# A change to a kernel

A Trainium2 kernel in Tile. Each change is traced through the code before it is run; then its result is given, and at the end why.

## The inputs

From the reference program:

~~~python
D_MODEL = 1024
BATCH = 1
SEQ = 512
DEPTH = 1
GRID_W = 64
CTX_LEN = 256
D_CONV = 1024
CONV_WIDTH = 31
N_HEADS = 8
QK_NOPE = 128
QK_ROPE = 64
V_DIM = 128
Q_LORA = 384
KV_LORA = 256
ROPE_THETA = 10000.0
Q_BLOCK = 128
ATTN_SCALE = (QK_NOPE + QK_ROPE) ** -0.5
D_FF = ((8 * D_MODEL // 3 + 255) // 256) * 256
EPS = 1e-6
_OFF_Q = 2 * D_CONV
_OFF_KV = _OFF_Q + Q_LORA
_OFF_KR = _OFF_KV + KV_LORA
_OFF_GATE = _OFF_KR + QK_ROPE
D_IN = _OFF_GATE + 2 * D_MODEL
kernel_name = "hybrid_conformer_mla_dit_block"
_first_inputs = setup_inputs
_narrow_inputs = setup_inputs
~~~

The reference program's inputs, by name, type and shape:

~~~text
x: float32 [1, 512, 1024]
c: float32 [1, 1024]
ctx: float32 [1, 256, 1024]
c_ctx: float32 [1024]
w_mod: float32 [1, 1024, 6144]
b_mod: float32 [1, 6144]
g_mix: float32 [1, 1024]
g_ffn: float32 [1, 1024]
w_in: float32 [1, 1024, 4800]
g_q: float32 [1, 384]
g_kv: float32 [1, 256]
w_uq: float32 [1, 384, 1536]
w_ukv: float32 [1, 256, 2048]
w_o_mla: float32 [1, 1024, 1024]
w_dw: float32 [1, 31, 1024]
b_dw: float32 [1, 1024]
ln_g: float32 [1, 1024]
ln_b: float32 [1, 1024]
w_pw: float32 [1, 1024, 1024]
w_out: float32 [1, 1024, 1024]
w_13: float32 [1, 1024, 5632]
w_2: float32 [1, 2816, 1024]
g_final: float32 [1024]
~~~

## The kernel

This version passes the check below.

~~~python
import itertools
from contextlib import ExitStack, contextmanager
import numpy as np
import concourse.bass as bass
import concourse.tile as tile
from concourse import mybir
from concourse._compat import with_exitstack
F32 = mybir.dt.float32
F32R = mybir.dt.float32r
AF = mybir.ActivationFunctionType
ALU = mybir.AluOpType
AX = mybir.AxisListType
ET = mybir.EngineType
PSUM = bass.MemoryType.PSUM
P = 128
D = 1024
KD = D // P
S = 512
C = 256
H = 8
TAPS = 31
PAD = TAPS // 2
FF = 2816
KF = FF // P
EPS = 1e-6
WB = 512
NB0 = 2
NB1 = 7
W_BUFS = 6
MODS = (3, 3, 3)
MCOLS = (2, 4, 7)
UPAD = 544
UW = 520
HW = 258
WARM = (34,)
EARLY = 3
DV = (0, 2, 5)
STAPS, PTAPS, KTAPS = 1, 2, 1
GATES = {6: (0,), 7: (1, 2)}
SCALE = (128 + 64) ** -0.5
VEC = {}
_off = 0
for _n, _w in (("cs", 16), ("b_mod", 48), ("g_mix", 8), ("g_ffn", 8), ("g_q", 3), ("g_kv", 2),
               ("b_dw", 8), ("ln_g", 8), ("ln_b", 8), ("g_final", 8)):
    VEC[_n] = (_off, _off + _w)
    _off += _w
NVEC = _off
@with_exitstack
def block_kernel(ctx: ExitStack, tc: tile.TileContext, I, out):
    nc = tc.nc
    pe, act, dve, pool, sp = nc.tensor, nc.scalar, nc.vector, nc.gpsimd, nc.sync
    cp = ctx.enter_context(tc.tile_pool(name="cp", bufs=1))
    wp = ctx.enter_context(tc.tile_pool(name="wp", bufs=3))
    ap = ctx.enter_context(tc.tile_pool(name="ap", bufs=58))
    tp = ctx.enter_context(tc.tile_pool(name="tp", bufs=3))
    sm = ctx.enter_context(tc.tile_pool(name="sm", bufs=4))
    bp = ctx.enter_context(tc.tile_pool(name="bp", bufs=4))
    pp = ctx.enter_context(tc.tile_pool(name="pp", bufs=1, space=PSUM))
    dp = ctx.enter_context(tc.tile_pool(name="dp", bufs=1, space=bass.MemoryType.DRAM))
    spill = [dp.tile([P, S], F32, name=f"spill{i}") for i in range(EARLY)]
    gate_ws = [None] * EARLY
    count = [0]
    def nm(s):
        count[0] += 1
        return f"{s}{count[0]}"
    @contextmanager
    def later(offset):
        tc.cur_priority += offset
        yield
        tc.cur_priority -= offset
    def slot(dt=F32, n=512):
        return ap.tile([P, n], dt, tag="act", name=nm("a"))
    def temp(n=512, dt=F32):
        return tp.tile([P, n], dt, tag="tmp", name=nm("t"))
    def small(n, tag="sm"):
        return sm.tile([P, n], F32, tag=f"{tag}{n}", name=nm("s"))
    def pair():
        return (bp.tile([P, 512], F32R, tag="ph", name=nm("ph"), bufs=3),
                bp.tile([P, 512], F32R, tag="pl", name=nm("pl"), bufs=3))
    def split_scaled(src, hi, lo):
        act.activation(hi, src, AF.Copy, scale=SCALE)
        dve.scalar_tensor_tensor(out=lo, in0=src, scalar=SCALE, in1=hi.bitcast(F32), op0=ALU.mult, op1=ALU.subtract)
    def split(src, hi, lo):
        act.copy(hi, src)
        dve.tensor_tensor(out=lo, in0=src, in1=hi.bitcast(F32), op=ALU.subtract)
    def load_w(src, n=1024):
        raw = wp.tile([P, n], F32, tag="wr", name=nm("wr"))
        sp.dma_start(out=raw, in_=src)
        return raw
    def w_slots(n):
        return tuple([wp.tile([P, WB], F32R, tag=t, name=nm(t), bufs=W_BUFS)[:, 0:min(WB, n - a)] for a in range(0, n, WB)]
                     for t in ("wh", "wl"))
    def wc(tiles, o, n=P):
        return tiles[o // WB][:, o % WB:o % WB + n]
    def w_hi(w, raw):
        for i, h in enumerate(w[0]):
            act.copy(h, raw[:, i * WB:i * WB + h.shape[-1]])
    def w_lo(w, raw, eng=None):
        for i, (h, l) in enumerate(zip(*w)):
            (eng or dve).tensor_tensor(out=l, in0=raw[:, i * WB:i * WB + h.shape[-1]], in1=h.bitcast(F32), op=ALU.subtract)
    def split_w(raw, n=1024, eng=None):
        w = w_slots(n)
        w_hi(w, raw)
        w_lo(w, raw, eng)
        return w
    def wtile(src, n=1024):
        return split_w(load_w(src, n), n)
    def mm3(ps, wh, wl, ah, al, first, last):
        pe.matmul(ps, lhsT=wh, rhs=ah, start=first, stop=False)
        pe.matmul(ps, lhsT=wh, rhs=al, start=False, stop=False)
        pe.matmul(ps, lhsT=wl, rhs=ah, start=False, stop=last)
    def gemm(ps, w, acts, sl=slice(None)):
        wh, wl = w
        n = len(acts)
        for k, (ah, al) in enumerate(acts):
            mm3(ps, wc(wh, k * P), wc(wl, k * P), ah[:, sl], al[:, sl], k == 0, k == n - 1)
    vec = cp.tile([P, NVEC], F32, name="vec")
    wd = cp.tile([P, len(DV), 32], F32, name="wd")
    sp.dma_start(out=vec, in_=I["vec"])
    sp.dma_start(out=wd, in_=I["w_dwc"])
    cst = cp.tile([P, 1152], F32, name="cst")
    ident, cos_t, sin_t = cst[:, 0:128], cst[:, 128:640], cst[:, 640:1152]
    stackr = cp.tile([P, 512], F32R, name="stackr")
    def v(name, i=None, n=1):
        a, b = VEC[name]
        return vec[:, a:b] if i is None else vec[:, a + i:a + i + n]
    ones = cp.tile([P, P], F32, name="ones")
    dve.memset(ones, 1.0)
    mhalf = cp.tile([P, 4], F32, name="mhalf")
    dve.memset(mhalf, -0.5)
    sc = cp.tile([P, 16], F32, name="sc")
    act.activation(sc, vec[:, 0:16], AF.Silu)
    bm1 = cp.tile([P, 16], F32, name="bm1")
    dve.tensor_scalar(out=bm1[:, 0:8], in0=v("b_mod", 8, 8), scalar1=1.0, scalar2=None, op0=ALU.add)
    dve.tensor_scalar(out=bm1[:, 8:16], in0=v("b_mod", 32, 8), scalar1=1.0, scalar2=None, op0=ALU.add)
    modc = cp.tile([P, 32], F32, name="modc")
    def rstd_cols(ps, n, nb):
        var = small(nb, "var")
        dve.tensor_scalar(out=var, in0=ps, scalar1=1.0 / n, scalar2=EPS, op0=ALU.mult, op1=ALU.add)
        r = small(nb, "rst")
        pool.tensor_tensor(out=r, in0=var, in1=mhalf[:, 0:nb], op=ALU.pow)
        return r
    def spread(r, nb, psp):
        dg = temp(nb * P)
        dve.tensor_tensor(
            out=dg.rearrange("p (b j) -> p b j", b=nb),
            in0=ident.unsqueeze(1).to_broadcast([P, nb, P]),
            in1=r.unsqueeze(2).to_broadcast([P, nb, P]), op=ALU.mult)
        bc = psp(nb * P)
        pe.matmul(bc, lhsT=ones, rhs=dg, start=True, stop=True)
        return bc
    def colsum(ps, sq, nb, first, last):
        for b in range(nb):
            pe.matmul(ps[:, b:b + 1], lhsT=sq[:, b * P:(b + 1) * P], rhs=ones[:, 0:1],
                      start=first and b == 0, stop=last and b == nb - 1)
    def ps_x(n=512):
        return pp.tile([P, 512], F32, tag="x", name=nm("px"), bufs=4)[:, 0:n]
    def ps_s():
        return pp.tile([P, 1024], F32, tag="s", name=nm("ps"), bufs=2)
    hx = [(slot(F32R), slot(F32R)) for _ in range(KD)]
    def wide():
        return bp.tile([P, 768], F32, tag="p", name=nm("p"))
    def mod_steps(c, after, acc):
        acc += [slot(), slot()]
        for kc in range(8):
            for e in range(2):
                md = wide()[:, 0:512]
                dve.tensor_copy(out=md[:, 0:1], in_=after[:, 0:1])
                sp.dma_start(out=md, in_=I["w_mod25"][c, kc, :, e * 512:e * 512 + 512])
                if kc:
                    dve.scalar_tensor_tensor(out=acc[e], in0=md, scalar=sc[:, 2 * kc:2 * kc + 1], in1=acc[e], op0=ALU.mult, op1=ALU.add)
                else:
                    dve.tensor_scalar(out=acc[e], in0=md, scalar1=sc[:, 2 * kc:2 * kc + 1], scalar2=None, op0=ALU.mult)
                yield
    def mod_chunk(c, after):
        acc = []
        pump(mod_steps(c, after, acc), 99)
        return acc
    def mod_cols(c, acc):
        ps = ps_x(8)
        for i in range(8):
            pe.matmul(ps[:, i:i + 1], lhsT=acc[i // 4][:, (i % 4) * P:(i % 4 + 1) * P], rhs=ones[:, 0:1], start=True, stop=True)
        col = modc[:, c * 8:c * 8 + 8]
        dve.tensor_tensor(out=col, in0=ps, in1=bm1[:, 8:16] if c == 2 else v("b_mod", 16 + c * 8, 8), op=ALU.add)
        if c == 0:
            dve.tensor_scalar(out=col, in0=col, scalar1=0.5, scalar2=None, op0=ALU.mult)
        elif c == 2:
            dve.tensor_tensor(out=col, in0=col, in1=v("g_ffn", 0, 8), op=ALU.mult)
    xs, mods, wq, hcs = [], [], [], []
    def md_tile():
        return bp.tile([P, 2 * UW], F32, tag="ur", name=nm("md"), bufs=4)[:, 0:D]
    def pads(tag):
        return bp.tile([P, 2, UPAD], F32R, tag=tag, name=nm(tag), bufs=1)
    def row_tile(j):
        t = pads(("u", "y")[j]).bitcast(F32).rearrange("p a b -> p (a b)")[:, 0:D]
        sp.dma_start(out=t, in_=I["crow"][:, j * D:j * D + D])
        return t
    def load_md(k):
        t = md_tile()
        sp.dma_start(out=t, in_=I["w_mod1"][k])
        return t
    def load_mod(k):
        t = [slot() for _ in range(2)]
        for j in range(2):
            sp.dma_start(out=t[j], in_=I["w_mod0"][k, :, 512 * j:512 * j + 512])
        mods.append((t, load_md(k)))
        t = wide()[:, 0:384]
        sp.dma_start(out=t, in_=I["w_kv"][k])
        wq.append(t)
    ab = ps_s()
    accx = [ab[:, 0:512], ab[:, 512:1024], ps_x()]
    tiny = ps_x
    def row_dot(md, row, col):
        dve.scalar_tensor_tensor(out=md, in0=md, scalar=1.0, in1=row, op0=ALU.mult, op1=ALU.mult, accum_out=col)
    mod_s = cp.tile([P, 32], F32, name="mod_s")
    def shift_dots(k):
        ps = tiny(2)
        for kc in range(8):
            pe.matmul(ps, lhsT=mods[k][0][kc // 4][:, (kc % 4) * P:(kc % 4 + 1) * P], rhs=sc[:, 2 * kc:2 * kc + 2],
                      start=kc == 0, stop=kc == 7)
        act.copy(mod_s[:, 2 * k:2 * k + 2], ps)
    def scale_dot(k):
        row_dot(mods[k][1], crow, mod_s[:, 16 + k:17 + k])
    def warm(n):
        ps = tiny(P)
        for _ in range(n):
            pe.matmul(ps, lhsT=ones, rhs=ones, start=True, stop=True)
    def shift_scale(k):
        ss = small(2, "ss")
        act.activation(ss[:, 0:1], mod_s[:, 2 * k:2 * k + 1], AF.Identity, bias=v("b_mod", k))
        dve.tensor_scalar(out=ss[:, 1:2], in0=mod_s[:, 16 + k:17 + k], scalar1=bm1[:, k:k + 1], scalar2=v("g_mix", k),
                          op0=ALU.add, op1=ALU.mult)
        return ss
    def pump(it, n):
        for _ in range(n):
            if next(it, it) is it:
                break
    kva, qa, kvac, cw = [], [], [], []
    conv, o_t = [None] * KD, [None] * H
    def mm_steps(ps, w, acts):
        wh, wl = w
        n = len(acts)
        for k, (ah, al) in enumerate(acts):
            a_, b_ = wc(wh, k * P), wc(wl, k * P)
            for i, (l, r) in enumerate(((a_, ah), (a_, al), (b_, ah))):
                pe.matmul(ps, lhsT=l, rhs=r, start=k == 0 and i == 0, stop=k == n - 1 and i == 2)
                yield
    def conv_steps(i, wg=None, wa=None):
        u = None if i in DV else pads("u")
        yield u
        ps = ps_x()
        yield from mm_steps(ps, wg() if wg else wtile(I["w_in"][3 + KD + i]), hx)
        sg = temp()
        act.activation(sg, ps, AF.Tanh, scale=0.5)
        ps = ps_x()
        yield from mm_steps(ps, wa() if wa else wtile(I["w_in"][3 + i]), hx)
        if i in DV:
            if not ys:
                ys.append(pads("y").bitcast(F32))
            u = ys[0][:, DV.index(i) % 2]
            if DV.index(i) < 2:
                pool.memset(u[:, 0:PAD], 0.0)
                pool.memset(u[:, PAD + S:], 0.0)
            dve.scalar_tensor_tensor(out=sg, in0=sg, scalar=1.0, in1=ps, op0=ALU.add, op1=ALU.mult)
            act.activation(u[:, PAD:PAD + S], sg, AF.Copy, scale=0.5)
            line.append(dve_taps(i, u))
            return
        pool.memset(u[:, :, 0:PAD].bitcast(F32), 0.0)
        pool.memset(u[:, :, PAD + S:].bitcast(F32), 0.0)
        dve.scalar_tensor_tensor(out=sg, in0=sg, scalar=1.0, in1=ps, op0=ALU.add, op1=ALU.mult)
        split(sg, u[:, 0, PAD:PAD + S], u[:, 1, PAD:PAD + S])
    ys, line = [], []
    def dve_taps(i, u):
        n = DV.index(i)
        a = slot()
        conv[i] = a
        for t in range(TAPS):
            w = wd[:, n, t:t + 1]
            if t == 0:
                dve.tensor_scalar(out=a, in0=u[:, 0:S], scalar1=w, scalar2=v("b_dw", i), op0=ALU.mult, op1=ALU.add)
            else:
                dve.scalar_tensor_tensor(out=a, in0=u[:, t:t + S], scalar=w, in1=a, op0=ALU.mult, op1=ALU.add)
            yield
    def taps(n):
        for _ in range(n):
            while line and next(line[0], line) is line:
                line.pop(0)
    def tap_rows(u, g):
        ur = bp.tile([P, 2, UW], F32R, tag="ur", name=nm("ur"), bufs=4)
        for s_ in range(4):
            pool.dma_start(out=ur[32 * s_:32 * s_ + 32].bitcast(F32), in_=u[32 * g:32 * g + 32, :, 8 * s_:8 * s_ + UW].bitcast(F32))
        return ur
    def tap_group(w, ur, g, parts):
        ps = ps_s()
        for q in range(2):
            dst = ps[:, q * 512:q * 512 + HW]
            for m in range(2):
                o = (2 * g + m) * P
                x = 4 * m + HW * q
                mm3(dst, wc(w[0], o), wc(w[1], o), ur[:, 0, x:x + HW], ur[:, 1, x:x + HW], m == 0, m == 1)
        e = bp.tile([P, 2 * HW], F32, tag="e", name=nm("e"), bufs=2)
        act.activation(e.rearrange("p (q n) -> p q n", q=2), ps.rearrange("p (q n) -> p q n", q=2)[:, :, 0:HW], AF.Copy, scale=0.5)
        for j in range(4):
            pool.dma_start(out=parts[j][32 * g:32 * g + 32, :], in_=e[32 * j:32 * j + 32, j:j + S])
    def tap_sum(i, parts):
        a = parts[0]
        conv[i] = a
        dve.scalar_tensor_tensor(out=a, in0=parts[1], scalar=v("b_dw", i), in1=a, op0=ALU.add, op1=ALU.add)
        for t in parts[2:]:
            dve.tensor_tensor(out=a, in0=a, in1=t, op=ALU.add)
    def evac(ps, n=512):
        h, l = slot(F32R), slot(F32R)
        split(ps, h, l)
        return h, l
    vt = {}
    def prep_v(wh, wl, g):
        tiles = []
        for j in range(3):
            ps = ps_x()
            for b in range(2):
                tb = 2 * j + b
                for k in range(2):
                    ah, al = kva[k] if tb < 4 else kvac[k]
                    o = (tb if tb < 4 else tb - 4) * P
                    dst = ps[:, b * 256:(b + 1) * 256]
                    rh, rl = wc(wh, k * 256, 256), wc(wl, k * 256, 256)
                    pe.matmul(dst, lhsT=ah[:, o:o + P], rhs=rh, start=k == 0, stop=False)
                    pe.matmul(dst, lhsT=ah[:, o:o + P], rhs=rl, start=False, stop=False)
                    pe.matmul(dst, lhsT=al[:, o:o + P], rhs=rh, start=False, stop=k == 1)
            tiles.append(evac(ps))
        vt[g] = tiles
    kt = {}
    def prep_kx(wh, wl, base):
        ps = ps_x()
        for k in range(2):
            o = base + k * P
            mm3(ps, wc(wh, o), wc(wl, o), kva[k][0], kva[k][1], k == 0, k == 1)
        return evac(ps)
    def prep_kc(wh, wl, base, h, kx):
        ps = ps_x(C)
        for k in range(2):
            o = base + k * P
            mm3(ps, wc(wh, o), wc(wl, o), kvac[k][0], kvac[k][1], k == 0, k == 1)
        kc = slot(F32R)
        split(ps, kc[:, 0:C], kc[:, C:2 * C])
        kt[h] = (kx, (kc[:, 0:C], kc[:, C:2 * C]))
    qn, qs = {}, {}
    def prep_qn(wh, wl, h):
        ps = ps_x()
        for k in range(3):
            mm3(ps, wc(wh, k * P), wc(wl, k * P), qa[k][0], qa[k][1], k == 0, k == 2)
        qn[h] = slot(F32R), slot(F32R)
        split_scaled(ps, *qn[h])
    def prep_qr(wh, wl):
        ps = ps_x()
        for k in range(3):
            o = 384 + k * P
            mm3(ps, wc(wh, o), wc(wl, o), qa[k][0], qa[k][1], k == 0, k == 2)
        return rope_split(rope_ts(ps))
    def rope_ts(ps):
        ts = []
        for tab in (cos_t, sin_t):
            t = temp()
            dve.tensor_tensor(out=t, in0=ps, in1=tab, op=ALU.mult)
            ts.append(t)
        return ts
    def rope_split(ts):
        o = []
        for t in ts:
            o.append(pair())
            split(t, *o[-1])
        return o
    def rope_sum(ps, terms, e):
        for i, hl in enumerate(terms):
            o = (2 * e + i) * P
            for j, x in enumerate(hl):
                pe.matmul(ps, lhsT=stackr[:, o:o + P], rhs=x, start=i + j == 0, stop=i + j == 2)
    def stack_q(h, terms):
        ps = ps_x()
        rope_sum(ps, terms, h % 2)
        t = slot(F32R)
        act.activation(t, ps, AF.Copy, scale=SCALE)
        dve.scalar_tensor_tensor(out=t[64:128, :], in0=ps[64:128, :], scalar=SCALE, in1=t[64:128, :].bitcast(F32),
                                 op0=ALU.mult, op1=ALU.subtract)
        qs[h] = t
    def prep(h):
        o = h % 2 * D
        n = 640 if o else D
        w = wtile(I["w_uq"][h // 2, :, o:o + n], n)
        if o:
            prep_qn(*w, h)
            kx = prep_kx(*w, n - 256)
            prep_kc(*w, n - 256, h, kx)
            return
        terms = prep_qr(*w)
        prep_qn(*w, h)
        kx = prep_kx(*w, n - 256)
        prep_kc(*w, n - 256, h, kx)
        stack_q(h, terms)
        prep_v(*wtile(I["w_uv"][h // 2], 512), h // 2)
        stack_q(h + 1, terms)
    def scores(h, qb):
        qh, ql = qn[h]
        (kxh, kxl), (kch, kcl) = kt[h]
        s = ps_s()
        q0 = qb * P
        for i, (l, rx_, rc_) in enumerate((
                (qh, kxh, kch), (qh, kxl, kcl), (ql, kxh, kch),
                (qs[h], krh, krc[:, 0:C]), (qs[h], krl, krc[:, C:2 * C]))):
            pe.matmul(s[:, 0:512], lhsT=l[:, q0:q0 + P], rhs=rx_, start=i == 0, stop=i == 4)
            pe.matmul(s[:, 512:768], lhsT=l[:, q0:q0 + P], rhs=rc_, start=i == 0, stop=i == 4)
        nmx = small(1, "nmx")
        dve.reduce_max(nmx, s[:, 0:768], axis=AX.X, negate=True)
        p = wide()
        den = small(1, "den")
        act.activation(p, s[:, 0:768], AF.Exp, bias=nmx, accum_out=den)
        r = small(1, "r")
        dve.reciprocal(r, den)
        act.activation(p, p, AF.Copy, scale=r)
        return p
    def attend(h, ps_, i, urs):
        g, e = h // 2, h % 2
        po = ps_x()
        if urs:
            w = wtile(I["w_dwx"][i])
            parts = [slot() for _ in range(4)]
        for kb in range(6):
            pt = ps_x()
            for qb in range(4):
                pe.transpose(pt[:, qb * P:(qb + 1) * P], ps_[qb][:, kb * P:(kb + 1) * P], ident)
            ph, pl = pair()
            split(pt, ph, pl)
            vh, vl = vt[g][kb // 2]
            o = (kb % 2) * 256 + e * P
            mm3(po, vh[:, o:o + P], vl[:, o:o + P], ph, pl, kb == 0, kb == 5)
            if urs and 1 <= kb <= 4:
                tap_group(w, urs[kb - 1], kb - 1, parts)
            taps(KTAPS)
        a = slot()
        act.copy(a, po)
        o_t[h] = a
        return (i, parts) if urs else None
    def gate_steps(i):
        ps = ps_x()
        yield from mm_steps(ps, gate_ws[i], hx)
        t = slot()
        act.activation(t, ps, AF.Tanh, scale=0.5)
        pool.dma_start(out=spill[i], in_=t)
    def gate_w(i, after=None):
        raw = wp.tile([P, D], F32, tag="wr", name=nm("wr"))
        if after is not None:
            act.copy(raw[:, 0:1], after[:, 0:1])
        sp.dma_start(out=raw, in_=I["w_in"][i])
        return split_w(raw)
    def gate(i, after=None, w=None):
        w = w or gate_w(i, after)
        ps = ps_x()
        gemm(ps, w, hx)
        t = slot()
        act.activation(t, ps, AF.Tanh, scale=0.5)
        return t
    sg_mla = [None] * KD
    def gate_mla(i, after=None, w=None):
        sg_mla[i] = gate(19 + KD + i, after, w)
    with tc.manual_schedule(engines={ET.PE, ET.DVE, ET.Activation, ET.Pool, ET.SP}):
        for k in range(KD):
            t = slot()
            sp.dma_start(out=t, in_=I["xT"][:, k, :])
            xs.append(t)
        crow = row_tile(0)
        sp.dma_start(out=ident, in_=I["cst"][:, 0:128])
        for k in range(4):
            load_mod(k)
        ssq = slot()
        for k in range(KD):
            sq = ssq if k == 0 else temp()
            act.activation(sq, xs[k], AF.Square)
            if k:
                dve.tensor_tensor(out=ssq, in0=ssq, in1=sq, op=ALU.add)
        act.activation(crow, crow, AF.Silu)
        warm(WARM[0])
        st = tiny(4)
        colsum(st, ssq, 4, True, True)
        r = rstd_cols(st, D, 4)
        shift_dots(0)
        w = w_slots(384)
        w_hi(w, wq[0])
        bc = spread(r, 4, tiny)
        scale_dot(0)
        ss = shift_scale(0)
        rx = slot()
        for k in range(KD):
            nxt = k + 1 < KD
            if k + 4 < KD:
                load_mod(k + 4)
            if k == 4:
                WS = [(I["w_qa"][j], D) for j in range(3)] + [(I["w_in"][3 + o], D) for o in (KD, 0, KD + 1, 1)]
                WS += [(I["w_in"][19 + KD - EARLY + i], D) for i in range(EARLY)] + [(I["w_in"][1], D), (I["w_in"][2], D)]
                WS += [(I["w_uq"][0, :, 0:D], D), (I["w_in"][0], D), (I["w_uv"][0], 512)]
                raws, ws, loaded = [load_w(*w_) for w_ in WS[:3]], [], [3]
                sp.dma_start(out=cst[:, 128:1152], in_=I["cst"][:, 128:1152])
                ccrow = row_tile(1)
                mats = slot()
                sp.dma_start(out=mats, in_=I["cst"][:, 1152:1664])
                cs = [slot() for _ in range(4)]
                for j in range(4):
                    sp.dma_start(out=cs[j], in_=I["ctxT"][:, j, :])
                ctxs = [cs[i // 2][:, (i % 2) * C:(i % 2) * C + C] for i in range(KD)]
            hh, hl = hx[k]
            t = temp()
            dve.scalar_tensor_tensor(out=t, in0=xs[k], scalar=ss[:, 1:2], in1=rx if k else bc, op0=ALU.mult, op1=ALU.mult)
            act.activation(hh, t, AF.Identity, bias=ss[:, 0:1])
            if k == 0:
                act.copy(rx, bc)
                w_lo(w, wq[0])
            if nxt:
                shift_dots(k + 1)
                scale_dot(k + 1)
            dve.scalar_tensor_tensor(out=hl, in0=t, scalar=ss[:, 0:1], in1=hh.bitcast(F32), op0=ALU.add, op1=ALU.subtract)
            for j in range(3):
                pe.matmul(accx[j], lhsT=wc(w[0], j * P), rhs=hh, start=k == 0, stop=False)
            if nxt:
                w2 = w_slots(384)
                w_hi(w2, wq[k + 1])
                ss = shift_scale(k + 1)
                w_lo(w2, wq[k + 1])
            for j in range(3):
                pe.matmul(accx[j], lhsT=wc(w[1], j * P), rhs=hh, start=False, stop=False)
            for j in range(3):
                pe.matmul(accx[j], lhsT=wc(w[0], j * P), rhs=hl, start=False, stop=k == KD - 1)
            if nxt:
                w = w2
            if k == KD - 2:
                mds = [load_md(j) for j in range(4)]
            if k == KD - 1:
                ws.append(split_w(raws.pop(0)))
                raws.append(load_w(*WS[3]))
                loaded[0] = 4
        def squares(srcs, n):
            o = []
            for p_ in srcs:
                sq = slot(n=n)
                act.activation(sq, p_, AF.Square)
                o.append(sq)
            return o
        def added(o):
            for sq in o[1:]:
                dve.tensor_tensor(out=o[0], in0=o[0], in1=sq, op=ALU.add)
            return o[0]
        def diag(r, n):
            dg = slot(n=n)
            dve.tensor_tensor(
                out=dg.rearrange("p (b j) -> p b j", b=n // P),
                in0=ident.unsqueeze(1).to_broadcast([P, n // P, P]),
                in1=r.unsqueeze(2).to_broadcast([P, n // P, P]), op=ALU.mult)
            return dg
        def bcast(dg, n):
            bc = tiny(n)
            pe.matmul(bc, lhsT=ones, rhs=dg, start=True, stop=True)
            o = slot(n=n)
            act.copy(o, bc)
            return o
        def latent_t(srcs, g, bc, dst, n):
            ts = []
            for i, s_ in enumerate(srcs):
                t = slot(n=n)
                dve.scalar_tensor_tensor(out=t, in0=s_, scalar=v(g, i), in1=bc, op0=ALU.mult, op1=ALU.mult)
                act.copy(dst[i][0], t)
                ts.append(t)
            return ts
        def latent_lo(ts, dst):
            for i, t in enumerate(ts):
                dve.tensor_tensor(out=dst[i][1], in0=t, in1=dst[i][0].bitcast(F32), op=ALU.subtract)
        for n_, lst in ((2, kva), (3, qa)):
            for _ in range(n_):
                lst.append((slot(F32R), slot(F32R)))
        krh, krl = slot(F32R), slot(F32R)
        krc = slot(F32R)
        for _ in range(2):
            h_ = slot(F32R)
            kvac.append((h_[:, 0:C], h_[:, C:2 * C]))
        def fill():
            for j in range(3):
                yield from mm_steps(accq[j], ws[j], hx)
            for i in range(2):
                it = conv_steps(i, lambda: ws[3 + 2 * i], lambda: ws[4 + 2 * i])
                us.append(next(it))
                yield from it
            for i in range(EARLY):
                gate_ws[i] = ws[7 + i]
                yield from gate_steps(i)
        def nxt_w(n=1):
            for _ in range(n):
                ws.append(split_w(raws.pop(0), WS[len(ws)][1]))
                if loaded[0] < len(WS):
                    raws.append(load_w(*WS[loaded[0]]))
                    loaded[0] += 1
        def dot():
            k = len(done)
            done.append(k)
            row_dot(mds[k], ccrow, mod_s[:, 24 + k:25 + k])
            if k + 4 < KD:
                mds.append(load_md(k + 4))
        done, us = [], []
        F = fill()
        misc = tiny()
        st_kv, st_q, st_c, st_c2 = misc[:, 0:4], misc[:, 4:8], misc[:, 8:10], misc[:, 10:12]
        ab = ps_s()
        accq = [ab[:, 0:512], ab[:, 512:1024], ps_x()]
        kq = added(squares(accx[0:2], S))
        pump(F, 9)
        colsum(st_kv, kq, 4, True, True)
        r_kv = rstd_cols(st_kv, 256, 4)
        tk = rope_ts(accx[2])
        nxt_w()
        tk = rope_split(tk)
        dg_kv = diag(r_kv, S)
        pump(F, 14)
        bc_kv = bcast(dg_kv, S)
        act.copy(stackr, mats)
        pump(F, 9)
        qq = squares(accq[0:1], S)
        rope_sum(accx[2], tk, 0)
        tkv = latent_t(accx[0:2], "g_kv", bc_kv, kva, S)
        act.copy(krh, accx[2])
        nxt_w()
        latent_lo(tkv, kva)
        dve.tensor_tensor(out=krl, in0=accx[2], in1=krh.bitcast(F32), op=ALU.subtract)
        pump(F, 18)
        qq += squares(accq[1:2], S)
        dve.tensor_tensor(out=qq[0], in0=qq[0], in1=qq[1], op=ALU.add)
        act.activation(ccrow, ccrow, AF.Silu)
        cq = squares(ctxs, C)
        nxt_w()
        dot()
        pump(F, 23)
        qq += squares(accq[2:3], S)
        q2 = slot()
        act.copy(q2, accq[2])
        dve.tensor_tensor(out=qq[0], in0=qq[0], in1=qq[2], op=ALU.add)
        nxt_w()
        dot()
        pump(F, 6)
        for i, sq in enumerate(cq):
            colsum(st_c, sq, 2, i == 0, i == KD - 1)
        r_c = rstd_cols(st_c, D, 2)
        dg_c = diag(r_c, C)
        pump(F, 4)
        colsum(st_q, qq[0], 4, True, True)
        r_q = rstd_cols(st_q, 384, 4)
        dot()
        dg_q = diag(r_q, S)
        pump(F, 14)
        bc_q = bcast(dg_q, S)
        tq = latent_t([accq[0], accq[1], q2], "g_q", bc_q, qa, S)
        nxt_w()
        latent_lo(tq, qa)
        dot()
        pump(F, 10)
        rc = bcast(dg_c, C)
        dot()
        nxt_w()
        dot()
        dot()
        dot()
        pump(F, 14)
        ssc = cp.tile([P, 16], F32, name="ssc")
        dve.tensor_tensor(out=ssc[:, 0:8], in0=mod_s[:, 0:16].rearrange("p (k e) -> p k e", e=2)[:, :, 1], in1=v("b_mod", 0, 8), op=ALU.add)
        dve.tensor_tensor(out=ssc[:, 8:16], in0=mod_s[:, 24:32], in1=bm1[:, 0:8], op=ALU.add)
        dve.tensor_tensor(out=ssc[:, 8:16], in0=ssc[:, 8:16], in1=v("g_mix", 0, 8), op=ALU.mult)
        nxt_w()
        pump(F, 24)
        ts = []
        for k in range(KD + 1):
            if k < KD:
                t = temp(C)
                dve.scalar_tensor_tensor(out=t, in0=ctxs[k], scalar=ssc[:, 8 + k:9 + k], in1=rc, op0=ALU.mult, op1=ALU.mult)
                hc = slot(F32R)
                hcs.append((hc[:, 0:C], hc[:, C:2 * C]))
                act.activation(hcs[k][0], t, AF.Identity, bias=ssc[:, k:k + 1])
                ts.append(t)
            if k:
                dve.scalar_tensor_tensor(out=hcs[k - 1][1], in0=ts[k - 1], scalar=ssc[:, k - 1:k], in1=hcs[k - 1][0].bitcast(F32),
                                         op0=ALU.add, op1=ALU.subtract)
            if k in (2, 5):
                nxt_w()
            if k:
                pump(F, 6)
        nxt_w()
        pump(F, 12)
        nxt_w()
        pump(F, 12)
        pkv = ps_x()
        gemm(pkv[:, 0:C], ws[10], hcs)
        pump(F, 12)
        gemm(pkv[:, C:2 * C], ws[11], hcs)
        kq = squares([pkv[:, 0:C], pkv[:, C:2 * C]], C)
        nxt_w()
        wu = ws[12]
        kq = added(kq)
        pump(F, 99)
        colsum(st_c2, kq, 2, True, True)
        r_c2 = rstd_cols(st_c2, 256, 2)
        terms = prep_qr(*wu)
        dg_c = diag(r_c2, C)
        nxt_w()
        prep_qn(*wu, 0)
        bc_c = bcast(dg_c, C)
        pkr = ps_x(C)
        gemm(pkr, ws[13], hcs)
        latent_lo(latent_t([pkv[:, 0:C], pkv[:, C:2 * C]], "g_kv", bc_c, kvac, C), kvac)
        nxt_w()
        split(pkr, krc[:, 0:C], krc[:, C:2 * C])
        stack_q(0, terms)
        kx = prep_kx(*wu, 768)
        stack_q(1, terms)
        prep_kc(*wu, 768, 0, kx)
        prep_v(*ws[14], 0)
    parts, wait = None, None
    cur = (1, us[1])
    for h in range(H):
        i, u = cur or (None, None)
        urs = [tap_rows(u, g) for g in range(4)] if cur else None
        pr = []
        it = conv_steps(h + 2) if h < 6 else iter(())
        u = next(it, None)
        cur = (h + 2, u) if h < 6 and h + 2 not in DV else None
        for qb in range(4):
            pr.append(scores(h, qb))
            taps(STAPS)
            if qb == 1:
                pump(it, 24)
        pump(it, 99)
        if parts:
            tap_sum(*parts)
        if h + 1 < H:
            prep(h + 1)
            taps(PTAPS)
        for j in GATES.get(h, ()):
            gate_mla(j, o_t[max(h - 2, 0)] if h > 1 else None)
        parts = attend(h, pr, i, urs)
    if parts:
        tap_sum(*parts)
    taps(99)
    for i in range(sum(len(g) for g in GATES.values()), KD):
        gate_mla(i, o_t[6])
    if True:
        maccs = [[], [], []]
        mods_it = itertools.chain(*(mod_steps(i, o_t[7], maccs[i]) for i in range(3)))
        tot = slot()
        for i in range(1, KD):
            dve.tensor_tensor(out=tot, in0=conv[0] if i == 1 else tot, in1=conv[i], op=ALU.add)
        sg_conv = [gate(19 + i, o_t[6]) for i in range(2)]
        mean = ps_x()
        pe.matmul(mean, lhsT=ones, rhs=tot, start=True, stop=True)
        ssq = slot()
        for i in range(KD):
            dve.scalar_tensor_tensor(out=conv[i], in0=mean, scalar=-1.0 / D, in1=conv[i], op0=ALU.mult, op1=ALU.add)
            sq = temp() if i else ssq
            act.activation(sq, conv[i], AF.Square)
            if i:
                dve.tensor_tensor(out=ssq, in0=ssq, in1=sq, op=ALU.add)
        for i in range(2, 7 - EARLY):
            sg_conv.append(gate(19 + i, o_t[6]))
            pump(mods_it, MODS[0])
        st = ps_x(4)
        colsum(st, ssq, 4, True, True)
        sg_conv.append(gate(19 + 7 - EARLY, o_t[6]))
        for i in range(EARLY):
            t = slot()
            act.copy(t[:, 0:1], o_t[6][:, 0:1])
            sp.dma_start(out=t, in_=spill[i])
            sg_conv.append(t)
        oa = []
        for h in range(H):
            a, b = slot(F32R), slot(F32R)
            split(o_t[h], a, b)
            oa.append((a, b))
        bc = spread(rstd_cols(st, D, 4), 4, ps_x)
        yc = []
        for i in range(KD):
            dve.tensor_tensor(out=conv[i], in0=conv[i], in1=bc, op=ALU.mult)
            t = temp()
            act.activation(t, conv[i], AF.Silu, bias=v("ln_b", i), scale=v("ln_g", i))
            a, b = slot(F32R), slot(F32R)
            split(t, a, b)
            yc.append((a, b))
        m1 = []
        for i in range(KD):
            w = wtile(I["w_o"][i])
            ps = ps_x()
            gemm(ps, w, oa)
            dve.scalar_tensor_tensor(out=sg_mla[i], in0=sg_mla[i], scalar=1.0, in1=ps, op0=ALU.add, op1=ALU.mult)
            m1.append(sg_mla[i])
            pump(mods_it, MODS[1])
        mg = []
        for i in range(KD):
            w = wtile(I["w_pw"][i])
            ps = ps_x()
            gemm(ps, w, yc)
            t = sg_conv[i]
            dve.scalar_tensor_tensor(out=t, in0=t, scalar=1.0, in1=ps, op0=ALU.add, op1=ALU.mult)
            dve.tensor_tensor(out=t, in0=t, in1=m1[i], op=ALU.add)
            a, b = slot(F32R), slot(F32R)
            split(t, a, b)
            mg.append((a, b))
            pump(mods_it, MODS[2])
            if i in MCOLS:
                mod_cols(MCOLS.index(i), maccs[MCOLS.index(i)])
        HALF = (slice(0, 256), slice(256, 512))
        x2 = []
        sq2 = slot()
        ssqs = [sq2[:, 0:256], sq2[:, 256:512]]
        def out_tile(i, ps, sl, hf):
            dve.scalar_tensor_tensor(out=x2[i][:, sl], in0=ps, scalar=modc[:, i:i + 1], in1=x2[i][:, sl], op0=ALU.mult, op1=ALU.add)
            for q in hf:
                sq = temp(256)
                act.activation(sq, x2[i][:, HALF[q]], AF.Square)
                if i == 0:
                    dve.tensor_copy(out=ssqs[q], in_=sq)
                else:
                    dve.tensor_tensor(out=ssqs[q], in0=ssqs[q], in1=sq, op=ALU.add)
        for i in range(KD):
            t = slot() if i < 5 else bp.tile([P, 2 * UW], F32, tag="ur", name=nm("x2"), bufs=4)[:, 0:S]
            act.copy(t[:, 0:1], m1[0][:, 0:1])
            sp.dma_start(out=t, in_=I["xT"][:, i, :])
            x2.append(t)
        for i in range(5):
            ps = ps_x()
            gemm(ps, wtile(I["w_out"][i]), mg)
            out_tile(i, ps, slice(0, 512), (0, 1))
        wo = {i: wtile(I["w_out"][i]) for i in (5, 6, 7)}
        hx2 = [(slot(F32R), slot(F32R)) for _ in range(KD)]
        gt = []
        def glu(pa, pb):
            a = temp()
            act.activation(a, pa, AF.Silu)
            t = temp()
            dve.tensor_tensor(out=t, in0=pb, in1=a, op=ALU.mult)
            h, l = pair() if len(gt) >= KF - 3 else (slot(F32R), slot(F32R))
            split(t, h, l)
            gt.append((h, l))
        def half(i, q, hooks={}):
            ps = ps_x(256)
            wh, wl = wo[i]
            for k in range(KD):
                if k in hooks:
                    hooks[k]()
                mm3(ps, wc(wh, k * P), wc(wl, k * P), mg[k][0][:, HALF[q]], mg[k][1][:, HALF[q]], k == 0, k == KD - 1)
            return ps
        def half_out(i, q, ps):
            sl = HALF[q]
            dve.scalar_tensor_tensor(out=x2[i][:, sl], in0=ps, scalar=modc[:, i:i + 1], in1=x2[i][:, sl], op0=ALU.mult, op1=ALU.add)
            sq = temp(256)
            act.activation(sq, x2[i][:, sl], AF.Square)
            if i < 7:
                dve.tensor_tensor(out=ssqs[q], in0=ssqs[q], in1=sq, op=ALU.add)
            return sq
        st, bcs, dgs, sq7 = [None, None], [None, None], [None, None], [None, None]
        def n_part(q):
            st[q] = ps_x(2)
            colsum(st[q], ssqs[q], 2, True, False)
        def n_sum(q):
            colsum(st[q], sq7[q], 2, False, True)
        def n_diag(q, r):
            dgs[q] = temp(256)
            dve.tensor_tensor(
                out=dgs[q].rearrange("p (b j) -> p b j", b=2),
                in0=ident.unsqueeze(1).to_broadcast([P, 2, P]),
                in1=r.unsqueeze(2).to_broadcast([P, 2, P]), op=ALU.mult)
        def n_bcast(q):
            bcs[q] = ps_x(256)
            pe.matmul(bcs[q], lhsT=ones, rhs=dgs[q], start=True, stop=True)
        pend = []
        def n_lo():
            if pend:
                q, k, t = pend.pop()
                hh, hl = hx2[k]
                dve.scalar_tensor_tensor(out=hl[:, HALF[q]], in0=t, scalar=modc[:, 8 + k:9 + k], in1=hh[:, HALF[q]].bitcast(F32),
                                         op0=ALU.add, op1=ALU.subtract)
        def n_hx(q, *ks):
            sl = HALF[q]
            for k in ks:
                t = temp(256)
                dve.scalar_tensor_tensor(out=t, in0=x2[k][:, sl], scalar=modc[:, 16 + k:17 + k], in1=bcs[q], op0=ALU.mult, op1=ALU.mult)
                act.activation(hx2[k][0][:, sl], t, AF.Identity, bias=modc[:, 8 + k:9 + k])
                n_lo()
                pend.append((q, k, t))
        def mm_half(ps, w, k, q):
            mm3(ps[:, HALF[q]], wc(w[0], k * P), wc(w[1], k * P), hx2[k][0][:, HALF[q]], hx2[k][1][:, HALF[q]], k == 0, k == KD - 1)
        raw = [load_w(I["w_13"][j]) for j in (0, KF, 1)]
        w13 = [w_slots(D) for _ in range(3)]
        with tc.manual_schedule(engines={ET.PE, ET.DVE, ET.Activation, ET.Pool}):
            half_out(5, 0, half(5, 0))
            half_out(6, 0, half(6, 0))
            ps = half(7, 0, {6: lambda: n_part(0)})
            sq7[0] = half_out(7, 0, ps)
            ps = half(5, 1, {4: lambda: n_sum(0)})
            r = rstd_cols(st[0], D, 2)
            n_diag(0, r)
            half_out(5, 1, ps)
            w_hi(w13[0], raw[0])
            w_lo(w13[0], raw[0], pool)
            ps = half(6, 1, {NB0: lambda: n_bcast(0)})
            n_hx(0, 0, 1)
            half_out(6, 1, ps)
            w_hi(w13[1], raw[1])
            w_lo(w13[1], raw[1], pool)
            n_hx(0, 2, 3)
            ps = half(7, 1, {6: lambda: n_part(1)})
            sq7[1] = half_out(7, 1, ps)
            n_hx(0, 4, 5)
            pa = ps_s()
            pb = ps_s()
            for k in range(KD):
                if k == 4:
                    n_sum(1)
                    r = rstd_cols(st[1], D, 2)
                    w_hi(w13[2], raw[2])
                    w_lo(w13[2], raw[2], pool)
                    n_hx(0, 6, 7)
                    n_diag(1, r)
                    n_lo()
                if k == NB1:
                    n_bcast(1)
                for j in range(2):
                    mm_half(pa[:, j * 512:j * 512 + 512], w13[j], k, 0)
            n_hx(1, *range(KD))
            n_lo()
            for k in range(KD):
                mm_half(pb, w13[2], k, 0)
            for k in range(KD):
                for j in range(2):
                    mm_half(pa[:, j * 512:j * 512 + 512], w13[j], k, 1)
            for k in range(KD):
                mm_half(pb, w13[2], k, 1)
        glu(pa[:, 0:512], pa[:, 512:1024])
        gemm(pb[:, 512:1024], wtile(I["w_13"][KF + 1]), hx2)
        glu(pb[:, 0:512], pb[:, 512:1024])
        for j in range(2, KF):
            ps = ps_s()
            pab = [ps[:, 0:512], ps[:, 512:1024]]
            for e, o in enumerate((j, KF + j)):
                w = wtile(I["w_13"][o])
                gemm(pab[e], w, hx2)
            glu(*pab)
            if j == 4:
                macc = mod_chunk(3, x2[0])
            if j == 14:
                mod_cols(3, macc)
        sq2 = slot()
        ssqs = [sq2[:, 0:256], sq2[:, 256:512]]
        PARTS = ((0, 8), (8, 16), (16, 22))
        def ff_tile(i, ps, sl, hf):
            dve.scalar_tensor_tensor(out=x2[i][:, sl], in0=ps, scalar=modc[:, 24 + i:25 + i], in1=x2[i][:, sl], op0=ALU.mult, op1=ALU.add)
            for q in hf:
                sq = temp(256)
                act.activation(sq, x2[i][:, HALF[q]], AF.Square)
                if i == 0:
                    dve.tensor_copy(out=ssqs[q], in_=sq)
                else:
                    dve.tensor_tensor(out=ssqs[q], in0=ssqs[q], in1=sq, op=ALU.add)
        def w_2(i):
            return [wtile(I["w_2"][i, :, a * P:b * P], (b - a) * P) for a, b in PARTS]
        def w2_gemm(ps, ws, sl, hooks={}):
            for (a, b), (wh, wl) in zip(PARTS, ws):
                for k in range(a, b):
                    if k in hooks:
                        hooks[k]()
                    o = (k - a) * P
                    mm3(ps, wc(wh, o), wc(wl, o), gt[k][0][:, sl], gt[k][1][:, sl], k == 0, k == KF - 1)
        for i in range(KD - 1):
            ps = ps_x()
            w2_gemm(ps, w_2(i), slice(0, 512))
            ff_tile(i, ps, slice(0, 512), (0, 1))
        ws = w_2(KD - 1)
        i = KD - 1
        st, dg, xg = [None, None], [None, None], [slot() for _ in range(KD)]
        def f_part(q):
            st[q] = ps_x(2)
            colsum(st[q], ssqs[q], 2, True, False)
        def f_sum(q, sq):
            colsum(st[q], sq, 2, False, True)
            r = rstd_cols(st[q], D, 2)
            dg[q] = temp(256)
            dve.tensor_tensor(
                out=dg[q].rearrange("p (b j) -> p b j", b=2),
                in0=ident.unsqueeze(1).to_broadcast([P, 2, P]),
                in1=r.unsqueeze(2).to_broadcast([P, 2, P]), op=ALU.mult)
        def f_out(q):
            sl = HALF[q]
            bc = ps_x(256)
            pe.matmul(bc, lhsT=ones, rhs=dg[q], start=True, stop=True)
            for k in range(0, KD, 2):
                t = slot()
                for e in range(2):
                    dve.tensor_tensor(out=t[:, HALF[e]], in0=xg[k + e][:, sl], in1=bc, op=ALU.mult)
                if k < KD - 2:
                    sp.dma_start(out=out[k:k + 2, :, sl].rearrange("k p s -> p k s"), in_=t.rearrange("p (k s) -> p k s", k=2))
                else:
                    for e in range(2):
                        sp.dma_start(out=out[k + e, :, sl], in_=t[:, HALF[e]])
        def f_tile(ps, q):
            sl = HALF[q]
            dve.scalar_tensor_tensor(out=x2[i][:, sl], in0=ps, scalar=modc[:, 24 + i:25 + i], in1=x2[i][:, sl], op0=ALU.mult, op1=ALU.add)
            sq = temp(256)
            act.activation(sq, x2[i][:, sl], AF.Square)
            act.activation(xg[i][:, sl], x2[i][:, sl], AF.Copy, scale=v("g_final", i))
            return sq
        with tc.manual_schedule(engines={ET.PE, ET.DVE, ET.Activation, ET.Pool}):
            ps = ps_x(256)
            w2_gemm(ps, ws, HALF[0])
            sq = f_tile(ps, 0)
            for k in range(KD - 1):
                act.activation(xg[k], x2[k], AF.Copy, scale=v("g_final", k))
            ps = ps_x(256)
            w2_gemm(ps, ws, HALF[1], {1: lambda: f_part(0), 4: lambda: f_sum(0, sq), 11: lambda: f_out(0), 18: lambda: f_part(1)})
            f_sum(1, f_tile(ps, 1))
            f_out(1)
def _rope_consts():
    f32 = np.float32
    t = np.arange(S)
    inv = (f32(10000.0) ** (-np.arange(0, 32, 2, dtype=f32) / f32(32))).astype(f32)
    tab = np.zeros((P, 1664), f32)
    for r in range(P):
        pos = (t // 64 if r % 64 < 32 else t % 64).astype(f32)
        ang = (pos * inv[r % 16]).astype(f32)
        tab[r, 128:640] = np.cos(ang)
        tab[r, 640:1152] = np.sin(ang) if r % 32 < 16 else -np.sin(ang)
    tab[:, 0:128] = np.eye(P, dtype=f32)
    i = np.arange(P)
    for e in range(2):
        src = 64 * e + i % 64
        for j, row in enumerate((src, src ^ 16)):
            tab[row, 1152 + (2 * e + j) * P + i] = 1.0
    return tab
def _cols(a):
    a = np.asarray(a).reshape(-1, P)
    return a.T
def _tiles(w):
    k, n = w.shape
    return np.ascontiguousarray(w.reshape(k // P, P, n // P, P).transpose(2, 1, 0, 3)).reshape(n // P, P, k)
def _layout(i):
    i = {n: np.asarray(a) for n, a in i.items()}
    w_in = i["w_in"][0]
    a, g, q, kv, kr, gc, gm = np.split(w_in, [1024, 2048, 2432, 2688, 2752, 3776], axis=1)
    w_kv = np.concatenate([kv, kr, kr], axis=1)
    uq = i["w_uq"][0].reshape(3, P, 4, 2, 192)
    ukv = i["w_ukv"][0].reshape(2, P, H, 2, P)
    qn = uq[..., :P].transpose(3, 2, 1, 0, 4).reshape(2, 4, P, 384)
    qr = uq[..., P:].transpose(2, 1, 0, 3, 4).reshape(4, P, 384)
    uk = ukv[:, :, :, 0].transpose(2, 1, 0, 3).reshape(4, 2, P, 256)
    mod = i["w_mod"][0].reshape(KD, P, 6, KD, P)
    o = {
        "xT": i["x"][0].T.reshape(KD, P, S).transpose(1, 0, 2),
        "ctxT": i["ctx"][0].T.reshape(4, 2, P, C).transpose(2, 0, 1, 3).reshape(P, 4, 2 * C),
        "cst": _rope_consts(),
        "vec": np.concatenate([
            np.stack([_cols(i["c"]), _cols(i["c_ctx"])], axis=2).reshape(P, 16), _cols(i["b_mod"]), _cols(i["g_mix"]), _cols(i["g_ffn"]),
            _cols(i["g_q"]), _cols(i["g_kv"]), _cols(i["b_dw"]), _cols(i["ln_g"]), _cols(i["ln_b"]),
            _cols(i["g_final"])], axis=1),
        "w_dwx": _tap_blocks(i["w_dw"][0]),
        "w_dwc": np.pad(i["w_dw"][0].reshape(TAPS, KD, P)[:, list(DV)].transpose(2, 1, 0), ((0, 0), (0, 0), (0, 1))),
        "w_mod0": mod[:, :, 0].transpose(2, 1, 0, 3).reshape(KD, P, D),
        "w_mod1": i["w_mod"][0][:, D:2 * D].T.reshape(KD, P, D),
        "crow": np.broadcast_to(np.concatenate([i["c"].reshape(D), i["c_ctx"].reshape(D)]), (P, 2 * D)),
        "w_mod25": mod[:, :, 2:6].transpose(2, 0, 1, 3, 4).reshape(4, KD, P, D),
        "w_kv": w_kv.reshape(KD, P, 384), "w_qa": _tiles(q),
        "w_in": _tiles(np.concatenate([kr, kr, kv, a, g, gc, gm], axis=1)),
        "w_uq": np.concatenate([qn[0], qr, uk[:, 0], qn[1], uk[:, 1]], axis=2),
        "w_uv": ukv[:, :, :, 1].reshape(2, P, 4, 256).transpose(2, 1, 0, 3).reshape(4, P, 512),
        "w_o": _tiles(i["w_o_mla"][0]),
        "w_pw": _tiles(i["w_pw"][0]),
        "w_out": _tiles(i["w_out"][0]),
        "w_13": _tiles(i["w_13"][0]),
        "w_2": _tiles(i["w_2"][0]),
    }
    return {n: np.ascontiguousarray(x) for n, x in o.items()}
def _tap_blocks(w):
    pad = np.zeros((32, D), np.float32)
    pad[:TAPS] = w
    pad = pad.reshape(4, 2, 4, KD, 4, 32)
    o = np.zeros((KD, 4, 32, 4, 2, 4, 32), np.float32)
    for c in range(32):
        o[:, :, c, :, :, :, c] = pad[..., c].transpose(3, 0, 4, 1, 2)
    return o.reshape(KD, P, D)
SHAPES = {
    "xT": (P, KD, S), "ctxT": (P, 4, 2 * C), "cst": (P, 1664), "vec": (P, NVEC),
    "w_dwx": (KD, P, D), "w_dwc": (P, len(DV), 32), "w_mod0": (KD, P, D), "w_mod1": (KD, P, D), "crow": (P, 2 * D), "w_mod25": (4, KD, P, D), "w_kv": (KD, P, 384), "w_qa": (3, P, D), "w_in": (35, P, D),
    "w_uq": (4, P, 1664), "w_uv": (4, P, 512), "w_o": (KD, P, D), "w_pw": (KD, P, D), "w_out": (KD, P, D),
    "w_13": (2 * KF, P, D), "w_2": (KD, P, FF),
}
def program():
    import concourse.bacc as bacc
    nc = bacc.Bacc("TRN2", target_bir_lowering=False, num_devices=1, dynamic_dma_scratch_size=2048)
    ins = {n: nc.dram_tensor(f"in_{n}_dram", s, F32, kind="ExternalInput").ap() for n, s in SHAPES.items()}
    out = nc.dram_tensor("out_0_dram", (KD, P, S), F32, kind="ExternalOutput").ap()
    with tile.TileContext(nc) as tc:
        block_kernel(tc, ins, out)
    return nc
def kernel(**inputs):
    from concourse.bass_utils import run_bass_kernel_spmd
    arrays = {f"in_{n}_dram": a for n, a in _layout(inputs).items()}
    r = run_bass_kernel_spmd(program(), [arrays], core_ids=[0])
    got = r.results[0]["out_0_dram"]
    return np.ascontiguousarray(got.reshape(D, S).T).reshape(1, S, D)
~~~

## The check

Each version is built for the chip and then run in the instruction-level simulator with its race detector on. The run must end, and the outputs must be finite and agree with the reference within bounds. A version can fail by a data race, a semaphore race, a deadlock, NaN or inf, wrong values, a read of memory that it has not written, or a refusal by the build. The simulator fills memory that was never written with NaN and refuses most reads of bytes that still belong to an earlier tile. Tile gives a tile its slot at its first write; tiles of one tag take their slots in the order in which the code first writes them, while other ready work may be reordered; a deadlock over slots is found when the kernel is built. The race detector takes semaphore waits and drains, with what follows from them, as order. Queue order serves between TensorE's matmuls and transposes, except in the row-tile case below; on another engine it does not order a compute instruction's write after an earlier compute instruction's read, whatever the distance. It also counts as data races, when nothing orders them, two engines on one PSUM bank and 32-partition quadrant, reads included; two matmuls from different row tiles of one tiling mode into one bank and quadrant; and two Pool instructions in which different Q7 cores both read or both write the same 16 partitions, the cores being counted from each operand's start partition. A wait on an engine's compute instruction covers its earlier compute instructions. Most reads of SBUF or PSUM bytes last written under another tensor's name are refused, padding included.

## Change 1, to the kernel above

~~~diff
--- before.py
+++ after.py
@@ -33,7 +33,7 @@
 UW = 520
 HW = 258
 WARM = (34,)
-EARLY = 3
+EARLY = 5
 DV = (0, 2, 5)
 STAPS, PTAPS, KTAPS = 1, 2, 1
 GATES = {6: (0,), 7: (1, 2)}
@@ -687,16 +687,20 @@
             if k:
                 pump(F, 6)
         nxt_w()
-        pump(F, 12)
+        pump(F, 24)
+        nxt_w()
+        pump(F, 22)
+        nxt_w()
+        pump(F, 4)
         nxt_w()
         pump(F, 12)
         pkv = ps_x()
-        gemm(pkv[:, 0:C], ws[10], hcs)
+        gemm(pkv[:, 0:C], ws[12], hcs)
         pump(F, 12)
-        gemm(pkv[:, C:2 * C], ws[11], hcs)
+        gemm(pkv[:, C:2 * C], ws[13], hcs)
         kq = squares([pkv[:, 0:C], pkv[:, C:2 * C]], C)
         nxt_w()
-        wu = ws[12]
+        wu = ws[14]
         kq = added(kq)
         pump(F, 99)
         colsum(st_c2, kq, 2, True, True)
@@ -707,7 +711,7 @@
         prep_qn(*wu, 0)
         bc_c = bcast(dg_c, C)
         pkr = ps_x(C)
-        gemm(pkr, ws[13], hcs)
+        gemm(pkr, ws[15], hcs)
         latent_lo(latent_t([pkv[:, 0:C], pkv[:, C:2 * C]], "g_kv", bc_c, kvac, C), kvac)
         nxt_w()
         split(pkr, krc[:, 0:C], krc[:, C:2 * C])
@@ -715,8 +719,18 @@
         kx = prep_kx(*wu, 768)
         stack_q(1, terms)
         prep_kc(*wu, 768, 0, kx)
-        prep_v(*ws[14], 0)
-    parts, wait = None, None
+        prep_v(*ws[16], 0)
+    tot, summed, tots = slot(), [], []
+    def add_tot():
+        done_ = summed + [i for n, i in enumerate(DV) if n < len(DV) - len(line)]
+        for i in done_ if h < 7 or parts is None else range(KD):
+            if i not in tots:
+                tots.append(i)
+                if len(tots) == 2:
+                    dve.tensor_tensor(out=tot, in0=conv[tots[0]], in1=conv[i], op=ALU.add)
+                elif len(tots) > 2:
+                    dve.tensor_tensor(out=tot, in0=tot, in1=conv[i], op=ALU.add)
+    parts = None
     cur = (1, us[1])
     for h in range(H):
         i, u = cur or (None, None)
@@ -733,6 +747,9 @@
         pump(it, 99)
         if parts:
             tap_sum(*parts)
+            summed.append(parts[0])
+        if h > 3:
+            add_tot()
         if h + 1 < H:
             prep(h + 1)
             taps(PTAPS)
@@ -742,14 +759,12 @@
     if parts:
         tap_sum(*parts)
     taps(99)
+    add_tot()
     for i in range(sum(len(g) for g in GATES.values()), KD):
         gate_mla(i, o_t[6])
     if True:
         maccs = [[], [], []]
         mods_it = itertools.chain(*(mod_steps(i, o_t[7], maccs[i]) for i in range(3)))
-        tot = slot()
-        for i in range(1, KD):
-            dve.tensor_tensor(out=tot, in0=conv[0] if i == 1 else tot, in1=conv[i], op=ALU.add)
         sg_conv = [gate(19 + i, o_t[6]) for i in range(2)]
         mean = ps_x()
         pe.matmul(mean, lhsT=ones, rhs=tot, start=True, stop=True)
~~~

### Trace

1. The diff, hunk by hunk.
- Hunk 1: `EARLY` 3 to 5. Touches `spill`, `gate_ws`, the list `WS`, `fill`, the tail loops over `7 - EARLY`, tags `wh`/`wl` (6 slots each), `act` (58 slots).
- Hunk 2: two more `nxt_w()` and new pump counts; `ws[10]`,`ws[11]`,`ws[12]` become 12, 13, 14.
- Hunk 3: `ws[13]` to `ws[15]`.
- Hunk 4: `ws[14]` to `ws[16]`; new `tot = slot()`, `add_tot`.
- Hunk 5: `summed.append`, `add_tot()` for h > 3.
- Hunk 6: final `add_tot()`; old `tot` loop removed.

2. `WS` indices: 0-2 `w_qa`, 3-6 conv weights, 7-11 gates `w_in[22..26]`, 12-13 `w_in[1]`,`w_in[2]`, 14 `w_uq`, 15 `w_in[0]`, 16 `w_uv`. All new indices match. Appends to `ws`: 1 in the k loop, 7 calls, 2 in the hcs loop give ws[0..9]; hunk 2 adds ws[10..13]; then ws[14], ws[15], ws[16]. 17 entries for 17 weights.

3. Is each weight present when `fill` indexes it? Steps: accq 0-71; conv 0 uses ws[3] from 72, ws[4] from 96; conv 1 uses ws[5] from 120, ws[6] from 144; gate i uses ws[7+i] from 168+24i.
Pump totals before the hcs loop: 9, 23, 32, 50, 73, 79, 83, 97, 107, 121, 145, with ws[7] appended at 121. In the loop, k=1..8 give 151, 157, 163, 169, 175, 181, 187, 193; ws[8] at 151, ws[9] at 169. Then ws[10] at 193, pump to 217 (step 216 needs ws[9]), ws[11], to 239, ws[12], to 243 (step 240 needs ws[10]), ws[13], to 255, `gemm` ws[12], to 267 (264 needs ws[11]), `gemm` ws[13], ws[14], drain to 288. Every index exists in time.

4. Can the six `wh` slots deadlock in the manual schedule? Each D-wide weight takes 2, so three weights are live; ws[n] needs the release of ws[n-3] while ws[n-2] and ws[n-1] are still live. ws[10] at 193 needs ws[7], last read at step 191. ws[11] at 217 needs ws[8], done at 215. ws[12] at 239 needs ws[9], steps 216-239. After 239 pumps, steps 0-238 are issued; step 239, the last matmul (k=7, i=2: `b_` = wl, columns 896), is not. `wh` of ws[9] was last read at step 238, so `w_hi` on ScalarE can proceed. `w_lo` of ws[12]: first `wl` tile reuses ws[9]'s first; the second waits on step 239, which is written later on TensorE. Step 239 reads ws[9] wl and `hx`, writes its PSUM tile, and needs nothing from that VectorE instruction; TensorE instructions ahead of it were all written before the `nxt_w`. No cycle forms.
The passing code has the same overlap: ws[9] at 169 needs ws[6], done at 167; ws[8] at 151 needs ws[5], done 143; old ws[11] at 205 needed ws[8], steps to 215. So a wait on later TensorE work already occurs, and resolves when that work needs no ScalarE or VectorE instruction queued behind.
ws[13] at 243 needs ws[10], steps 240-263. ScalarE `w_hi` blocks until step 262. Steps 243-254 follow, then `gemm(pkv, ws[12])`: ws[12] was split earlier in both queues; `pkv = ps_x()` needs a bank. Live `x` tiles: `misc`, gate 3's `ps`, `pkv`; gate 2's Tanh was issued at pump 241, before ws[13]. A slot is free. Steps 255-263 run, ws[10] is released, ws[13] proceeds. Step 264 opens gate 4's `ps`: `misc`, `pkv`, gate 3, gate 4 make 4 of 4; gate 3's Tanh sits behind `w_hi` ws[13], which is unblocked. ws[14] needs a release of ws[12] (done) while ws[11] is live: free slots exist. Steps 267-287 need nothing behind it. The weight tags do not lock.

5. Gates in the tail. `sg_conv`: i=0,1; `range(2, 2)` empty; `gate(19 + 2)`; five spills of `w_in[22..26]`. Eight entries in order. Each `spill[i]` is written by `gate_steps` before the read. The removed loop drops 2×3 pumps of `mods_it` (48 steps: 16 per chunk).

6. Do the pumps still reach each chunk before `mod_cols`? Before: 6 pumps in the gate loop, 24 in `w_o` (30), then 3 per `w_pw` trip. `mod_cols(0)` at i=2 after 39, `mod_cols(1)` at i=4 after 45 (needs 32), `mod_cols(2)` at i=7 after 54, capped at 48. Now: 0 + 24 + 24 = 48 pumps. At i=2: 33 ≥ 16. At i=4: 39 ≥ 32. At i=7: 48, and `pump` precedes `mod_cols`; each `next` runs one step up to its `yield`, so 48 calls issue all 48 steps. Exactly enough; `acc` is complete.

7. `add_tot`: does it read a conv tile before it is finished? `tap_sum` order: attend(0) handles i=1, summed at h=1. `cur` at h=0 is None (2 in DV); h=1 gives 3, attended at h=2, summed at h=3; 4 attended h=3, summed h=4; 5 in DV; 6 attended h=5, summed h=6; 7 attended h=6, summed h=7.
DV lines: conv 0 appended in `fill`, conv 2 at h=0, conv 5 at h=3's final pump. Taps per head: 4+2+6=12. Before `add_tot` at h=4: 52 taps: conv 0 finished and popped (31), conv 2 at 21. `line` = [2, 5], length 2, so n<1: only conv 0. done_ = 1,3,4,0. All appended by h=4, so the count formula holds.
h=5: 64 taps; conv 2 popped at call 63; `line`=[5]; adds 2. h=6: 76; adds 6; conv 5 at 14.

8. h=7: `parts` is (7, …) from attend(6), not None, so `range(KD)` is used: adds 5 and 7. Taps issued by then: 7×12+4 = 88. Conv 5 has 88−62 = 26 of 31 taps. Check of the count: `taps(n)` does one successful `next` per call; h=0..6 each have 4 STAPS, PTAPS 2 (h+1<8), 6 KTAPS; h=7 adds 4 before `add_tot`. `line` is never empty: conv 2 joins at h=0, conv 5 at h=3 while conv 2 is unfinished. No `taps` call exists in the manual block. So `tot` takes conv[5] without taps t=26..30. The final `add_tot` has `parts` None, and 5 is already in `tots`, so nothing is re-added.

9. Consequence. Tile orders the read between tap 25 and tap 26, so no race; data are finite. `mean` lacks the sum over 128 channels of 5 taps, divided by 1024. Relative to conv's spread: sqrt(128×5/31)/1024 ≈ 0.0044, more if the terms are not zero-mean. The kernel carries hi/lo splits for fp32 accuracy; the bound itself is not printed. An error of about 0.4% in every normalised conv channel, passing through `w_pw`, a gate and the modulation gate, is far above fp32 rounding.

10. `act` slots: `tot` is live from h=4, one slot more; the spills load five at once but replace two gate tiles; `mod_steps` accumulators now start later and live into the `w_pw` loop, as before. The peak against 58 cannot be formed exactly; a slot deadlock at build is possible.

11. Weighing. The build-time slot deadlock of step 10 would come first but is only possible. The incomplete conv[5] in `tot` is certain on every schedule. The forecast is finite values that differ from the reference.

Verdict before the run: it gives wrong values (chance of passing: 17 in 100).

### Result

The version deadlocked.

~~~text
DeadlockException: Deadlock detected!
Tile a857_3719 (needed by I-3721, InstTensorTensor from kernel.py::85) is waiting for a slot of tag 'act' of pool 'ap' (bufs=58); all of that tag's slots are held by a10_108, a11_109, a12_110, a133_562, a134_563, a135_564, a136_565, a137_566, a138_567, a139_568, a13_111, a140_569, a141_570, a142_571, a143_572, a144_573, a145_574, a146_575, a147_576, a14_112, a15_113, a16_114, a1_99, a2_100, a343_1468, a353_1508, a3_101, a401_1704, a431_1862, a4_102, a521_2246, a579_2484, a591_2532, a5_103, a610_2643, a674_2916, a675_2917, a677_2933, a678_2934, a680_2950, a681_2951, a690_2975, a6_104, a720_3133 [cut]
Tile px876_3777 (needed by I-3778, InstMatmult from kernel.py::430) is waiting for a slot of tag 'x' of pool 'pp' (bufs=4); all of that tag's slots are held by px855_3705, px858_3722, px861_3739, px863_3749.
Tile e890_3866 (needed by I-3867, InstActivation from kernel.py::302) is waiting for a slot of tag 'e' of pool 'bp' (bufs=2); all of that tag's slots are held by e880_3802, e885_3834.
Tile ps904_3940 (needed by I-3941, InstMatmult from kernel.py::410) is waiting for a slot of tag 's' of pool 'pp' (bufs=2); all of that tag's slots are held by ps889_3853, ps894_3885.
If the tiles on a line above must be live at the same time, raise bufs= for their tag or give some of them another tag.
  line 1119, in kernel: r = run_bass_kernel_spmd(program(), [arrays], core_ids=[0])
  line 1113, in program: with tile.TileContext(nc) as tc:
~~~

## Why change 1 failed

Another version passed the same check. Against the failing version:

~~~diff
--- before.py
+++ after.py
@@ -720,16 +720,16 @@
         stack_q(1, terms)
         prep_kc(*wu, 768, 0, kx)
         prep_v(*ws[16], 0)
-    tot, summed, tots = slot(), [], []
+    tot, summed, tots = [], [], []
     def add_tot():
-        done_ = summed + [i for n, i in enumerate(DV) if n < len(DV) - len(line)]
-        for i in done_ if h < 7 or parts is None else range(KD):
+        for i in summed + [i for n, i in enumerate(DV) if n < len(DV) - len(line)]:
             if i not in tots:
                 tots.append(i)
                 if len(tots) == 2:
-                    dve.tensor_tensor(out=tot, in0=conv[tots[0]], in1=conv[i], op=ALU.add)
+                    tot.append(slot())
+                    dve.tensor_tensor(out=tot[0], in0=conv[tots[0]], in1=conv[i], op=ALU.add)
                 elif len(tots) > 2:
-                    dve.tensor_tensor(out=tot, in0=tot, in1=conv[i], op=ALU.add)
+                    dve.tensor_tensor(out=tot[0], in0=tot[0], in1=conv[i], op=ALU.add)
     parts = None
     cur = (1, us[1])
     for h in range(H):
@@ -748,7 +748,7 @@
         if parts:
             tap_sum(*parts)
             summed.append(parts[0])
-        if h > 3:
+        if h > 6:
             add_tot()
         if h + 1 < H:
             prep(h + 1)
@@ -758,6 +758,7 @@
         parts = attend(h, pr, i, urs)
     if parts:
         tap_sum(*parts)
+        summed.append(parts[0])
     taps(99)
     add_tot()
     for i in range(sum(len(g) for g in GATES.values()), KD):
@@ -767,7 +768,7 @@
         mods_it = itertools.chain(*(mod_steps(i, o_t[7], maccs[i]) for i in range(3)))
         sg_conv = [gate(19 + i, o_t[6]) for i in range(2)]
         mean = ps_x()
-        pe.matmul(mean, lhsT=ones, rhs=tot, start=True, stop=True)
+        pe.matmul(mean, lhsT=ones, rhs=tot[0], start=True, stop=True)
         ssq = slot()
         for i in range(KD):
             dve.scalar_tensor_tensor(out=conv[i], in0=mean, scalar=-1.0 / D, in1=conv[i], op0=ALU.mult, op1=ALU.add)
~~~

The `act` tag runs one slot short. `if h > 3: add_tot()` first writes `tot` at h=4, and `tot` stays live until `mean`. Counting the `nm` numbers through the code places `a857_3719` in `prep_v` of `prep(6)` at h=5, as the low half of `evac` at j=1: `px855` and `px858` are j=1 and j=2, `px861` is `stack_q(7)`, and the held `a674` to `a681` are `vt[2]`.

Live `act` tiles there:
- `hx`: 16
- `kva`, `qa`, `krh`, `krl`, `krc`, `kvac`: 15
- `conv` 0 to 5: 6
- `o_t` 0 to 4: 5
- `vt[2]`: 6
- head 6 (`qn`, `kx`, `kc`, `qs`): 6
- `vt[3]` so far: 3
- `tot`: 1

The sum is 58, so `a857` is the 59th. The next release is `vt[2][0]`, after kb=1 of `attend(5)`, whose `pt` (`px876`) needs an `x` slot. Three `x` tiles wait for `act` evacuation and `px863` is `po`, which closes the cycle. The rule comes from the message (`bufs=58`, `bufs=4`) and from Tile's first-write order per tag.

Without `tot`, as in the original kernel, `a857` is the 58th tile, `px855` frees and kb=1 runs. The repair's `if h > 6` delays that first write past this peak, which is a cure. Moving the `slot()` call does not matter, since slots come at first write. Dropping `range(KD)` removes the values fault that the trace found in step 8.

On a chip. The build stops while the instructions are being ordered, so no program exists and nothing reaches a chip.

The trace in hindsight. Step 10 went wrong: "The peak against 58 cannot be formed exactly; a slot deadlock at build is possible." It noted that `tot` is live from h=4, then turned to the spills and the `mod_steps` accumulators in the tail. It never counted the head loop, where `tot` was the only new tile.

Every term of that count is printed. In `prep(6)` at h=5, 31 resident tiles, 11 `conv` and `o_t` tiles, `vt[2]`, head 6's six tiles, three of `vt[3]` and `tot` fill 58. `vt[2]` is released only by `attend`, which shares the four `ps_x` slots with the blocked evacuations.

Step 11 then ranked the uncounted deadlock below the values fault, although a build failure comes first. The arithmetic of step 8 holds: 88 taps, 26 of 31 for conv 5. Its effect on the outputs is not run, and the passing version does not have that fault.

To carry over. When a change moves the first write of a long-lived tile earlier, into a loop that shares its pool tag, count that tag's live tiles at the loop's fullest point. Then check whether the next release needs a slot of another tag that the waiting tile keeps occupied.
